# A change to a kernel

A Trainium2 kernel in Tile. Each change is traced through the code before it is run; then its result is given, and at the end why.

## The inputs

From the reference program:

~~~python
D_MODEL = 1024
BATCH = 1
SEQ = 1024
DEPTH = 2
GRID_W = 64
CTX_LEN = 256
D_FF = 4 * D_MODEL
NORM_EPS = 1e-6
ROPE_THETA = 10000.0
Q_BLOCK = 128
N_MOD = 6
MLA_HEADS = 8
MLA_Q_RANK = 256
MLA_KV_RANK = 128
MLA_NOPE = 64
MLA_ROPE = 32
MLA_V = 64
ML_HEADS = 4
ML_DK = 128
ML_DV = 128
ML_CONV = 3
ML_CHUNK = 128
ML_F_BIAS_LO = 3.0
ML_F_BIAS_HI = 6.0
GQA_HEADS = 8
GQA_KV_HEADS = 2
GQA_GROUP = GQA_HEADS // GQA_KV_HEADS
GQA_DH = 128
N_GATES = 4 * ML_HEADS
EVEN_WIDTHS = (MLA_Q_RANK, MLA_KV_RANK, MLA_ROPE, 2 * ML_HEADS * ML_DK, ML_HEADS * ML_DV, ML_HEADS * ML_DV, N_GATES)
EVEN_SPLITS = tuple(int(s) for s in np.cumsum(EVEN_WIDTHS)[:-1])
EVEN_IN = sum(EVEN_WIDTHS)
EVEN_MIX = MLA_HEADS * MLA_V + ML_HEADS * ML_DV
ODD_SPLITS = (GQA_HEADS * GQA_DH, (GQA_HEADS + GQA_KV_HEADS) * GQA_DH)
ODD_IN = (GQA_HEADS + 2 * GQA_KV_HEADS) * GQA_DH
ODD_MIX = GQA_HEADS * GQA_DH
kernel_name = 'hybrid_mla_mlstm_gqa_dit_block'
_first_inputs = setup_inputs
~~~

The reference program's inputs, by name, type and shape:

~~~text
x: float32 [1, 1024, 1024]
c: float32 [1, 1024]
ctx: float32 [1, 256, 1024]
c_ctx: float32 [1024]
l0_ada_w: float32 [1024, 6144]
l0_ada_b: float32 [6144]
l0_norm1: float32 [1024]
l0_w_in: float32 [1024, 2480]
l0_mla_q_norm: float32 [256]
l0_mla_w_uq: float32 [256, 768]
l0_mla_kv_norm: float32 [128]
l0_mla_w_ukv: float32 [128, 1024]
l0_ml_conv: float32 [3, 1024]
l0_ml_gate_b: float32 [16]
l0_ml_head_norm: float32 [512]
l0_w_out: float32 [1024, 1024]
l0_norm2: float32 [1024]
l0_w1: float32 [1024, 4096]
l0_w2: float32 [4096, 1024]
l1_ada_w: float32 [1024, 6144]
l1_ada_b: float32 [6144]
l1_norm1: float32 [1024]
l1_w_in: float32 [1024, 1536]
l1_q_norm: float32 [128]
l1_k_norm: float32 [128]
l1_w_out: float32 [1024, 1024]
l1_norm2: float32 [1024]
l1_w1: float32 [1024, 4096]
l1_w2: float32 [4096, 1024]
final_norm: float32 [1024]
~~~

## The kernel

This version passes the check below. Parts that the changes do not touch are left out, as marked.

~~~python
import math
from contextlib import ExitStack
import numpy as np
import concourse.bass as bass
import concourse.tile as tile
from concourse import mybir
from concourse._compat import with_exitstack
F32 = mybir.dt.float32
F32R = mybir.dt.float32r
AF = mybir.ActivationFunctionType
OP = mybir.AluOpType
AX = mybir.AxisListType
PSUM = bass.MemoryType.PSUM
DRAM = bass.MemoryType.DRAM
P = 128
# ... lines 16 to 19 left out
T = CTX + SEQ
NTT = T // P
# ... lines 22 to 39 left out
def body(ctx: ExitStack, tc: tile.TileContext, a, out, dbg=None, mark=lambda label: None):
    nc = tc.nc
    act, dve, pool, pe = nc.scalar, nc.vector, nc.gpsimd, nc.tensor
    def load(dst, src):
        nc.sync.dma_start(dst, src)
    def dump(name, ap):
        if dbg is not None and name in dbg:
            pool.dma_start(dbg[name], ap)
    consts = ctx.enter_context(tc.tile_pool(name="consts", bufs=1))
    dram = ctx.enter_context(tc.tile_pool(name="dram", bufs=1, space=DRAM))
    actp = ctx.enter_context(tc.tile_pool(name="actp", bufs=1, reuse_waits="tile"))
    ident = consts.tile([P, P], F32, name="ident")
    load(ident, a["ident"])
# ... lines 53 to 73 left out
        pe.matmul(ps, whi, xhi, start=start, stop=False)
        pe.matmul(ps, whi, xlo, start=False, stop=False)
        pe.matmul(ps, wlo, xhi, start=False, stop=stop)
    def split_w(raw, hi, lo, eng_hi=act, eng_lo=pool):
        if eng_hi is act:
            act.copy(hi, raw)
        else:
            eng_hi.tensor_copy(hi, raw)
        eng_lo.tensor_tensor(lo, raw, hi.bitcast(F32), op=OP.subtract)
    def adaln(*args, **kw):
        for _ in adaln_steps(*args, **kw):
            pass
    def adaln_small(L, g, psp, tmpp):
        w = a[f"l{L}_ada_w"]
        ps = psp.tile([P, 512], F32, name="ps_ada", tag="N", bufs=2)
        for k in range(KT):
            raw = [tmpp.tile([P, 512], F32, name="ada_raw", tag=t, bufs=n)
                   for t, n in (("sq", 2), ("sq", 2), ("acc", 1), ("rs", 1))]
            for j in range(4):
                load(raw[j], w[k * P:(k + 1) * P, g * 2048 + j * 512:g * 2048 + (j + 1) * 512])
            yield
            for j in range(4):
                pe.matmul(ps[32 * j:32 * j + 32, :], cs[:, k, :], raw[j], start=(k == 0), stop=(k == KT - 1))
        adaln_end(L, g, ps, psp.tile([P, 4, P], F32, name="pt_ada", tag="N", bufs=2), tmpp, "sq")
        yield
    def adaln_steps(L, g, rawp, psp, tmpp, ptag, araw=None, stag="ada_sb"):
        w = a[f"l{L}_ada_w"]
# ... lines 101 to 108 stand in the diff
                              start=(k == 0), stop=(k == KT - 1))
            yield
        adaln_end(L, g, ps, psp.tile([P, 4, P], F32, name="pt_ada", tag=ptag), tmpp, stag)
    def adaln_first(rawp, psp):
        w = a["l0_ada_w"].rearrange("p (w e c) -> p w e c", w=6, e=2)
        raws = {}
        def fetch(e, k):
            raws[e, k] = rawp.tile([P, 2, 512], F32, name="ada_raw", tag="ada_raw")
            load(raws[e, k], w[k * P:(k + 1) * P, 0:2, e, :])
        def mm(e, k, ps):
            for j in range(4):
                pe.matmul(ps[32 * j:32 * j + 32, :], cs[:, k, :], raws[e, k][:, j // 2, (j % 2) * 256:(j % 2) * 256 + 256],
                          start=(k == 0), stop=(k == KT - 1))
        def end(e, ps):
            sb = rawp.tile([P, 1024], F32, name="ada_sb", tag="ada_raw")[:, 0:256]
            act.copy(sb, ps)
            pt = psp.tile([P, 2, P], F32, name="pt_ada", tag="ada")
            for i in range(2):
                pe.transpose(pt[:, i, :], sb[:, i * P:(i + 1) * P], ident)
            ptv = pt.rearrange("p i (w q c) -> p w q i c", w=2, q=2)
# ... lines 129 to 132 left out
            for r in (1, 0):
# ... lines 134 to 137 left out
                dve.scalar_tensor_tensor(t[:, r, o:o + 4], m[:, 8 + o:12 + o], 1.0, V("l0_norm1")[:, o:o + 4],
                                         op0=OP.add, op1=OP.mult)
        return fetch, mm, end
    def adaln_end(L, g, ps, pt, tmpp, stag):
        sb = (tmpp.tile([P, 1024], F32, name="ada_sb", tag=stag)[:, 0:512] if stag == "ada_raw"
              else tmpp.tile([P, 512], F32, name="ada_sb", tag=stag, bufs=2))
        act.copy(sb, ps)
        for i in range(4):
            pe.transpose(pt[:, i, :], sb[:, i * P:(i + 1) * P], ident)
        ptv = pt.rearrange("p i (j c) -> p j i c", j=4)
# ... lines 148 to 152 left out
    def coef(L, which):
        gname, ci = (f"l{L}_norm1", 1) if which == 1 else (f"l{L}_norm2", 4)
        t = consts.tile([P, 2, 8], F32, name=f"coef{L}{which}")
        for r in range(2):
            dve.scalar_tensor_tensor(t[:, r, :], mods[L][:, r, ci * 8:ci * 8 + 8], 1.0, V(gname),
                                     op0=OP.add, op1=OP.mult)
# ... lines 159 to 168 left out
    class Slots:
        def __init__(self):
            self.n = {"w_hi": 0, "w_lo": 0}
        def tile(self, shape, dt, name, tag):
            u = self.n[tag] % 2
            self.n[tag] += 1
            return actp.tile(shape, dt, name=name, tag=f"act_{tag[2:]}{u}0")
    def split_half(src, hi, lo, rawp, eng_lo=pool):
        raw = rawp.tile([P, 512], F32, name="raw", tag="raw")
        n = 1
        for d in src.shape[1:]:
            n *= d
        r = raw[:, :n]
        if len(src.shape) == 3:
            r = r.rearrange("p (k c) -> p k c", k=src.shape[1])
        load(r, src)
        split_w(r, hi, lo, eng_lo=eng_lo)
    def load_wmov(src, c0, n, wp, rawp, pairs=(0, 1, 2, 3), got=None):
        sv = src.rearrange("(k p) c -> p k c", p=P)
        his, los = got if got is not None else ([], [])
        for j in pairs:
            hi = wp.tile([P, 2, 512], F32R, name="w_hi", tag="w_hi")
            lo = wp.tile([P, 2, 512], F32R, name="w_lo", tag="w_lo")
            for i in range(2):
                split_half(sv[:, 2 * j + i, c0:c0 + n], hi[:, i, :n], lo[:, i, :n], rawp, eng_lo=pool if i else dve)
            his.append(hi)
            los.append(lo)
        return his, los
    def load_w256(src, c0, wp, rawp):
        sv = src.rearrange("(k p) c -> p k c", p=P)
        his, los = [], []
        for j in range(2):
            hi = wp.tile([P, 4, 256], F32R, name="w_hi", tag="w_hi")
            lo = wp.tile([P, 4, 256], F32R, name="w_lo", tag="w_lo")
            for i in range(2):
                ks = slice(2 * i, 2 * i + 2)
                split_half(sv[:, 4 * j + 2 * i:4 * j + 2 * i + 2, c0:c0 + 256], hi[:, ks, :], lo[:, ks, :], rawp,
                           eng_lo=pool if i else dve)
            his.append(hi)
            los.append(lo)
        return his, los
    def load_wsta(src, wp, rawp, eng_lo=None):
        hi = wp.tile([P, KT, P], F32R, name="w_hi", tag="w_hi")
        lo = wp.tile([P, KT, P], F32R, name="w_lo", tag="w_lo")
        for i in range(2):
            ks = slice(4 * i, 4 * i + 4)
            split_half(src[:, ks, :], hi[:, ks, :], lo[:, ks, :], rawp, eng_lo=eng_lo or (pool if i else dve))
        return hi, lo
    def rsqrt(y, v, w):
        act.activation(y, v, AF.Ln)
        act.activation(y, y, AF.Exp, scale=-0.5)
        dve.tensor_tensor(w, y, y, op=OP.mult)
        dve.scalar_tensor_tensor(w, v, -0.5, w, op0=OP.mult, op1=OP.mult)
        dve.scalar_tensor_tensor(y, w, 1.5, y, op0=OP.add, op1=OP.mult)
    def rstd_small(y, ss, n, pool_):
        v = pool_.tile(list(ss.shape), F32, name="rsv")
        w = pool_.tile(list(ss.shape), F32, name="rsw")
        dve.tensor_scalar(v, ss, 1.0 / n, EPS, op0=OP.mult, op1=OP.add)
        rsqrt(y, v, w)
    def rstd_block(xk, n, psp, tmpp, ptag="N", adder=dve):
# ... lines 229 to 237 left out
        ps = psp.tile([P, 512], F32, name="ps_sum", tag=ptag)
# ... lines 239 to 242 left out
        act.activation(v[:, :n], ps[:, :n], AF.Identity, bias=epsc, scale=1.0 / D)
        rsqrt(rs[:, :n], v[:, :n], w[:, :n])
        return rs
    class Norm:
# ... lines 247 to 249 left out
        def sq(self, k):
# ... lines 251 to 253 left out
            if self.adder is pe:
                self.squares(1)
                self.sqs.append((k, sq))
# ... lines 257 to 264 left out
        def squares(self, most):
            while self.sqs and most:
                k, sq = self.sqs.pop(0)
# ... lines 268 to 271 left out
        def total(self):
            n, tmpp = self.n, self.tmpp
            if self.adder is pe:
# ... lines 275 to 282 left out
            act.activation(v[:, :n], ps[:, :n], AF.Identity, bias=epsc, scale=1.0 / D)
            rsqrt(self.rs[:, :n], v[:, :n], w[:, :n])
        def out(self, k, t0, cA, cB, A, lo_eng=dve):
# ... lines 286 to 288 left out
            dve.scalar_tensor_tensor(u[:, :n], self.xk(k), cA[:, k:k + 1], self.rs[:, :n], op0=OP.mult, op1=OP.mult)
            act.activation(hi, u[:, :n], AF.Identity, bias=cB[:, k:k + 1])
            if lo_eng is dve:
                dve.scalar_tensor_tensor(lo, u[:, :n], cB[:, k:k + 1], hi.bitcast(F32), op0=OP.add, op1=OP.subtract)
            else:
                act.activation(u[:, :n], u[:, :n], AF.Identity, bias=cB[:, k:k + 1])
                pool.tensor_tensor(lo, u[:, :n], hi.bitcast(F32), op=OP.subtract)
    class Queue:
        def __init__(self):
            self.q = []
        def put(self, *fns):
            self.q.extend(fns)
        def step(self, n=1):
            for _ in range(min(n, len(self.q))):
                self.q.pop(0)()
        def drain(self):
            self.step(len(self.q))
    class Act:
        def __init__(self, what, halves=(0, 1), blks=(0, 1, 2)):
            self.h = {}
            for u in halves:
                for b in blks:
                    for part in ("hi", "lo"):
                        self.h[part, u, b] = actp.tile([P, 4, BLK_ALL[b][1]], F32R, name=f"{what}_{part}{u}{b}",
                                                       tag=f"act_{part}{u}{b}")
        def at(self, part, k, t0, n):
            b = blk_of(t0)
            o = t0 - BLK_ALL[b][0]
            t = self.h[part, k // 4, b]
            assert o + n <= BLK_ALL[b][1]
            return t[:, k % 4, o:o + n]
        def hi(self, k, t0, n):
            return self.at("hi", k, t0, n)
        def lo(self, k, t0, n):
            return self.at("lo", k, t0, n)
        def half(self, part, u, t0, n):
            b = blk_of(t0)
            o = t0 - BLK_ALL[b][0]
            return self.h[part, u, b][:, :, o:o + n]
    def dump_act(name, A):
        if dbg is not None and name in dbg:
# ... lines 330 to 339 left out
    H1 = Act("hA")
    mid = ExitStack()
    lv = mid.enter_context(tc.tile_pool(name="lv", bufs=1, side="right", reuse_waits="tile"))
# ... lines 343 to 346 left out
    misc = lv.tile([P, NTT, 416], F32, name="misc")
# ... lines 348 to 352 left out
    psp = sm.enter_context(tc.tile_pool(name="psP", bufs=3, space=PSUM, reuse_waits="tile"))
    def p_misc(tts):
        for tt in tts:
            ps = psp.tile([P, 512], F32, name="ps_m", tag="A")
            token_proj(H1, tt, w_misc, ps[:, :432])
            act.copy(misc[:, tt, :], ps[:, :416])
            act.copy(gat[:, tt, :], ps[:, 416:432])
    with ExitStack() as s:
        rawp = s.enter_context(tc.tile_pool(name="ada_rawp", bufs=8, reuse_waits="tile"))
# ... lines 362 to 379 left out
        fetch, mm, end = adaln_first(rawp, nps)
# ... lines 381 to 386 left out
        ps = [nps.tile([P, 256], F32, name="ps_ada", tag="ada") for e in range(2)]
# ... lines 388 to 392 left out
        nm.append(x_norm(1))
# ... lines 394 to 406 left out
        nm.append(x_norm(2))
        mark("p_misc")
        for i in range(4):
            p_misc((2 * i,))
            if i < 3:
                nm[i + 2].total()
                if i < 2:
                    nm.append(x_norm(i + 3))
# ... lines 415 to 419 left out
    with ExitStack() as s:
        s.enter_context(sm)
        tmpp = s.enter_context(tc.tile_pool(name="w0tmp", bufs=2, reuse_waits="tile"))
# ... lines 423 to 437 left out
        for c0 in range(0, NTT, 4):
# ... lines 439 to 441 left out
            for i in range(n):
                pe.transpose(pf[:, i, :], gpad[:, c0 + i, :], ident)
                pe.transpose(pb[:, i, :], gpad[:, SIG[c0 + i], :], jmat)
            sl = slice(c0 * P, (c0 + n) * P)
            pfv = pf.rearrange("p i t -> p (i t)")[:, :n * P]
            pbv = pb.rearrange("p i t -> p (i t)")[:, :n * P]
            act.copy(GI[0:4, sl], pfv[0:4])
            dve.tensor_copy(GF[0:4, sl], pfv[64:68])
            act.copy(GI[32:36, sl], pbv[32:36])
# ... lines 451 to 459 left out
        dve.scalar_tensor_tensor(t1, GF, -1.0, GF, op0=OP.mult, op1=OP.min)
# ... lines 461 to 465 left out
        dve.scalar_tensor_tensor(GF, GF, 0.0, t1, op0=OP.min, op1=OP.subtract)
# ... lines 467 to 470 left out
        dve.tensor_tensor_scan(b, reset, GF, 0.0, op0=OP.mult, op1=OP.add)
# ... lines 472 to 476 left out
        dve.tensor_tensor(QA[0:64, :], gi, b, op=OP.subtract)
        dve.tensor_tensor(b, b, mx[:, 1:T + 1], op=OP.subtract)
        act.copy(QA[64:128, :], b)
        act.activation(QB[0:64, :], mx[:, 1:T + 1], AF.Exp, scale=-1.0)
        mprev = ch(mx[:, 0:T])[:, :, 0:1]
        nMe = ch(b)[:, :, P - 1:P]
        dve.tensor_tensor(ch(t1), ch(b), mprev.to_broadcast([64, NTT, P]), op=OP.add)
        act.activation(QB[64:128, :], t1, AF.Exp, bias=lnsc[0:64])
        dve.tensor_tensor(ch(GF), ch(QA[0:64, :]), nMe.to_broadcast([64, NTT, P]), op=OP.add)
# ... lines 486 to 490 left out
        selv = ident[0:64, 0:64].rearrange("p (a b) -> p a b", b=32)[:, :, 0:4]
        for c in range(NTT):
            dve.tensor_scalar(d2[:, c], selv, d1[:, c, :], None, op0=OP.mult)
# ... lines 494 to 499 left out
        for c in range(NTT):
            pq = gps.tile([P, 3, P], F32, name="pq", tag="pf")
            for i, q in enumerate((QA, QB, GI)):
                pe.transpose(pq[:, i, :], q[:, c * P:(c + 1) * P], ident)
            for d in range(2):
                src = pq.rearrange("p i (u w) -> p i u w", u=2)[:, :, :, 32 * d:32 * d + 4]
                dst = (col[:, 0, c] if d == 0 else colb[:, c]).rearrange("p (i u) h -> p i u h", u=2)
                dve.tensor_copy(dst, src)
# ... lines 508 to 510 left out
        for d in range(2):
# ... lines 512 to 514 left out
            pe.transpose(pr[0:80, :], cr, ident)
            rw = gp.tile([P, P], F32, name="rows", bufs=2)
            act.copy(rw[0:80, :], pr[0:80, :])
# ... lines 518 to 521 left out
        for tt in range(NTT):
            for i, (c0, n) in enumerate(((0, 256), (256, 128))):
                sq = lp.tile([P, 256], F32, name="msq", bufs=2)
                act.activation(sq[:, :n], misc[:, tt, c0:c0 + n], AF.Square, accum_out=lst[:, tt, i:i + 1])
        for i, n in enumerate((256, 128)):
            rstd_small(lrs[:, :, i], lst[:, :, i], n, lp)
        for tt in range(NTT):
            for i, (c0, n) in enumerate(((0, 256), (256, 128))):
                mv = misc[:, tt, c0:c0 + n]
                dve.tensor_scalar(mv, mv, lrs[:, tt, i:i + 1], None, op0=OP.mult)
        ckt = lp.tile([P, 2, NTT, 16], F32, name="ckt", bufs=1)
        load(ckt, a["tab_kpe"])
        x0, x1 = misc[:, :, 384:400], misc[:, :, 400:416]
        kt_ = [lp.tile([P, NTT, 16], F32, name=f"kpt{i}", bufs=1) for i in range(4)]
        for i, (xx, c) in enumerate(((x0, 0), (x1, 1), (x1, 0), (x0, 1))):
            pool.tensor_tensor(kt_[i], xx, ckt[:, c], op=OP.mult)
        pool.tensor_tensor(x0, kt_[0], kt_[1], op=OP.subtract)
# ... lines 539 to 542 left out
        load(hn, a["l0_ml_head_norm"].rearrange("(o f) -> o f", o=1).to_broadcast([P, 512]))
        for tt in range(NTT):
# ... lines 545 to 548 left out
            dve.tensor_tensor(og, og, hn, op=OP.mult)
# ... lines 550 to 557 left out
    with ExitStack() as s:
        psp = s.enter_context(tc.tile_pool(name="psP2", bufs=3, space=PSUM, reuse_waits="tile"))
        tmpp = s.enter_context(tc.tile_pool(name="w0tmp2", bufs=1, reuse_waits="tile"))
        mark("p_qk")
        cvo = VEC["conv"][0]
        for ft in range(8):
            fhi, flo = load_wsta(a["w0_qk"][ft], w0p, w0raw)
            pre = tmpp.tile([P, T + 4], F32, name="pre", tag="pre", bufs=1)
            for c in (0, 257, 258, T + 3):
                pool.memset(pre[:, c:c + 1], 0.0)
            for (t0, n, r) in BLK_ALL:
# ... lines 569 to 573 left out
                act.copy(pre[:, o:o + n], ps[:, :n])
            for (t0, n, o) in ((0, 256, 1), (256, 1024, 259)):
                dst = qk[:, ft, t0:t0 + n]
                w = [vec[:, cvo + ft * 3 + j:cvo + ft * 3 + j + 1] for j in range(3)]
                dve.tensor_scalar(dst, pre[:, o:o + n], w[1], None, op0=OP.mult)
                dve.scalar_tensor_tensor(dst, pre[:, o - 1:o - 1 + n], w[0], dst, op0=OP.mult, op1=OP.add)
                dve.scalar_tensor_tensor(dst, pre[:, o + 1:o + 1 + n], w[2], dst, op0=OP.mult, op1=OP.add)
                last_silu = act.activation(dst, dst, AF.Silu)
        mark("p_v")
        table_after(last_silu)
        w = load_wmov(a["w0_v"], 0, 512, w0p, w0raw)
        for tt in range(NTT):
            ps = psp.tile([P, 512], F32, name="ps_v", tag="A")
            token_proj(H1, tt, w, ps)
            act.copy(vaug[:, tt, :, 0:128], ps.rearrange("p (h e) -> p h e", h=4))
    w0s.close()
    dump("misc", misc)
    dump("qk", qk)
    dump("vaug", vaug)
    mark("mlstm")
    mix = Act("mix", halves=(1,))
    with ExitStack() as s:
        mp = s.enter_context(tc.tile_pool(name="mlw", bufs=1, reuse_waits="tile"))
        masks = mp.tile([P, 2, P], F32, name="masks")
        load(masks, a["masks"])
# ... lines 599 to 605 stand in the diff
        C = [mp.tile([P, 4, 129], F32, name=f"C{d}") for d in range(2)]
        mps = s.enter_context(tc.tile_pool(name="mps", bufs=1, space=PSUM, reuse_waits="tile"))
        visited = set()
        def decays(c, d):
            cl = col[:, d, c]
            src = rows_d[d, c * 8:c * 8 + 8].rearrange("(o q h) t -> o q h t", o=1, q=2)
            bd = wk_.tile([P, 4, P], F32, name="bd", bufs=3)
            load(bd, src[:, 0].to_broadcast([P, 4, P]))
            bq = None
            if c > 0:
                bq = wk_.tile([P, 4, P], F32, name="bq", bufs=3)
                load(bq, src[:, 1].to_broadcast([P, 4, P]))
            Dm = wk_.tile([P, 4, P], F32, name="Dm", bufs=3)
            for h in range(4):
                dve.scalar_tensor_tensor(Dm[:, h, :], bd[:, h, :], cl[:, 0, h:h + 1], masks[:, d, :],
                                         op0=OP.add, op1=OP.min)
            act.activation(Dm, Dm, AF.Exp, bias=lnsc)
            return Dm, bq
        def intra(c, d, Dm, bq):
            n = c if d == 0 else SIG[c]
            tsl = slice(n * P, (n + 1) * P)
            cl = col[:, d, c]
            pS = mps.tile([P, 4, P], F32, name="pS", tag="S")
            for h in range(4):
                pe.matmul(pS[:, h, :], qk[:, 4 + h, tsl], qk[:, h, tsl], start=True, stop=True)
            St = wk_.tile([P, 4, P], F32, name="St")
            dve.tensor_tensor(St, pS, Dm, op=OP.mult)
            qs = wk = None
            if c > 0:
                qs = wk_.tile([P, 4, P], F32, name="qs")
                pool.tensor_tensor(qs, bq, qk[:, 0:4, tsl], op=OP.mult)
            if c < NTT - 1:
                pk = mps.tile([P, 4, P], F32, name="pk", tag="pk")
                for h in range(4):
                    pe.transpose(pk[:, h, :], qk[:, 4 + h, tsl], ident)
                wk = wk_.tile([P, 4, P], F32, name="wk")
                for h in range(4):
                    act.activation(wk[:, h, :], pk[:, h, :], AF.Copy, scale=cl[:, 4, h:h + 1])
            return St, qs, wk
        def mstep(c, d, St, qs, wk):
# ... lines 646 to 657 left out
            if c < NTT - 1:
                for u in range(2):
# ... lines 660 to 662 left out
                    ups.append(up)
            for u, up in enumerate(ups):
                for h in (2 * u, 2 * u + 1):
                    if c == 0:
                        dve.tensor_copy(C[d][:, h, :], up[:, h % 2, :])
                    else:
                        dve.scalar_tensor_tensor(C[d][:, h, :], C[d][:, h, :], dec[:, c, d, h:h + 1],
                                                 up[:, h % 2, :], op0=OP.mult, op1=OP.add)
# ... lines 671 to 674 left out
            for h in range(4):
                src = num[h // 2][:, h % 2, 0:128]
                if first:
                    act.activation(hb(n)[:, h, :], src, AF.Copy, scale=dn[:, h:h + 1])
                else:
                    dve.scalar_tensor_tensor(hb(n)[:, h, :], src, dn[:, h:h + 1], hb(n)[:, h, :],
                                             op0=OP.mult, op1=OP.add)
            return None if first else n
        def readout(n):
# ... lines 684 to 692 left out
            pool.tensor_tensor(y, y, rr.unsqueeze(2).to_broadcast([P, 4, P]), op=OP.mult)
            pool.tensor_tensor(y, y, og.rearrange("p (h e) -> p h e", h=4), op=OP.mult)
            return n, y
        def readout_t(n, y, psp, tag, bufs):
            py = psp.tile([P, 4, P], F32, name="py", tag=tag, bufs=bufs)
            for h in range(4):
                pe.transpose(py[:, h, :], y[:, h, :], ident)
            mh, ml = mix.half("hi", 1, n * P, P), mix.half("lo", 1, n * P, P)
            act.copy(mh, py)
            dve.tensor_tensor(ml, py, mh.bitcast(F32), op=OP.subtract)
        ada = (x for L, g in ((0, 1), (0, 2))
               for x in adaln_steps(L, g, None, mps, wk_, "ada", araw))
        steps = [(c, d) for c in range(NTT) for d in range(2)]
        dcy = [decays(*steps[0]), decays(*steps[1])]
        ahead, done, outs = intra(*steps[0], *dcy.pop(0)), [], []
        for i, (c, d) in enumerate(steps):
            cur = ahead
            if i + 1 < len(steps):
                ahead = intra(*steps[i + 1], *dcy.pop(0))
            if i + 2 < len(steps):
                dcy.append(decays(*steps[i + 2]))
            n = mstep(c, d, *cur)
            if done:
                outs.append(readout(done.pop()))
                while len(outs) > 2:
                    readout_t(*outs.pop(0), mps, "bc", 1)
            if n is not None:
                done.append(n)
            next(ada, None)
        outs.append(readout(done.pop()))
        assert next(ada, None) is None
        coef(0, 2)
    mlx.close()
    dump("mods", mods[0])
    dump("mods1", mods[1])
    def attn_pools(s):
        spp = s.enter_context(tc.tile_pool(name="attp", bufs=4, reuse_waits="tile"))
        sp = s.enter_context(tc.tile_pool(name="att", bufs=1, reuse_waits="tile"))
        ps = s.enter_context(tc.tile_pool(name="attps", bufs=1, space=PSUM, reuse_waits="tile"))
        return sp, spp, ps
    def rsums(sp, sm, rsum):
        if sm.shape[-1] > 1:
            tot = sp.tile([P, 2], F32, name="tot", bufs=2)
            dve.tensor_reduce(tot, sm, axis=AX.X, op=OP.add)
# ... lines 737 to 743 stand in the diff
        def plan(u, ta):
            nk = nk_of(u)
            ch = [(0, 256)] if nk == 256 else [(1024, 256), (0, 512), (512, 512)]
            m = len(ch)
            S = {}
            def open_():
                S["mx"] = sp.tile([P, 2, 3], F32, name="mxs", bufs=3)
                S["nm"] = sp.tile([P, 2], F32, name="nm", bufs=3)
                S["sm"] = sp.tile([P, 2, 3], F32, name="sm", bufs=3)
                S["q"] = q_of(u)
                S["k"] = k_of(u)
                sb = ps.tile([P, 2, 256], F32, name="sb", tag="S", bufs=7)
                for qi in range(2):
                    S[qi, 0] = sb[:, qi, :]
                    mm(qi, 0)
                if m == 1:
                    dve.tensor_reduce(S["nm"], sb, axis=AX.X, op=OP.max, negate=True)
                else:
                    dve.tensor_reduce(S["mx"][:, :, 0], sb, axis=AX.X, op=OP.max)
            def mm(qi, i):
                k0, n = ch[i]
                qh, ql = S["q"]
                kh, kl = S["k"]
                mm3(S[qi, i], qh[:, qi * P:(qi + 1) * P], ql[:, qi * P:(qi + 1) * P], kh[:, k0:k0 + n],
                    kl[:, k0:k0 + n], True, True)
            def piece(qi, i):
                S[qi, i] = ps.tile([P, 512], F32, name="st", tag="S", bufs=7)
                mm(qi, i)
                dve.tensor_reduce(S["mx"][:, qi, i:i + 1], S[qi, i], axis=AX.X, op=OP.max)
                if i == m - 1:
                    dve.tensor_reduce(S["nm"][:, qi:qi + 1], S["mx"][:, qi, 0:m], axis=AX.X, op=OP.max, negate=True)
            def ex(qi, i):
                if i == 0:
                    S["p", qi] = spp.tile([P, T], F32, name="pt")
                k0, n = ch[i]
                act.activation(S["p", qi][:, k0:k0 + n], S[qi, i], AF.Exp, bias=S["nm"][:, qi:qi + 1],
                               accum_out=S["sm"][:, qi, i:i + 1])
            nkt = nk // P
            ng = nkt // 2
            def tr(g):
                tp = ps.tile([P, 2, 256], F32, name="tp", tag="S", bufs=7)
                for kk in range(2):
                    for qi in range(2):
                        kt = 2 * g + kk
                        pe.transpose(tp[:, kk, qi * P:(qi + 1) * P], S["p", qi][:, kt * P:(kt + 1) * P], ident)
                hi = sp.tile([P, 2, 256], F32R, name="phi", bufs=2)
                lo = sp.tile([P, 2, 256], F32R, name="plo", bufs=2)
                act.copy(hi, tp)
                dve.tensor_tensor(lo, tp, hi.bitcast(F32), op=OP.subtract)
                S["g", g] = (hi, lo)
            def pv(g):
                if g == 0:
                    S["o"] = ps.tile([P, 256], F32, name="o", tag="O", bufs=1)
                hi, lo = S.pop(("g", g))
                for kk in range(2):
                    ops = v_of(u, 2 * g + kk)
# ... lines 800 to 810 stand in the diff
                end = ta + 1
                tb = ta + 3
            else:
                for j, (qi, i) in enumerate(((0, 1), (0, 2), (1, 1), (1, 2))):
                    put(ta + 1 + j, 1, lambda qi=qi, i=i: piece(qi, i))
                for qi in range(2):
                    for i in range(3):
                        put(ta + 3 + 2 * qi + i // 2, 3, lambda qi=qi, i=i: ex(qi, i))
# ... lines 819 to 824 stand in the diff
            tb = max(tb, tb_free)
            for g in range(ng):
                put(tb + g, 0, lambda tr=tr, g=g: tr(g))
                put(tb + g + 1, 2, lambda pv=pv, g=g: pv(g))
            put(tb + ng, 4, lambda u=u, S=S: post(u, S["o"], S["sm"][:, :, 0:(1 if nk_of(u) == 256 else 3)]))
            tb_free = tb + ng
            ta = max(end, tb_free - 7)
        for t in sorted(at):
            for _, _, fn in sorted(at[t], key=lambda x: (x[0], x[1])):
                fn()
    with ExitStack() as s:
        mp = s.enter_context(tc.tile_pool(name="mla", bufs=1, reuse_waits="tile"))
        lat = mp.tile([P, 3, 2, T], F32R, name="lat")
        kop = [mp.tile([P, 2, T], F32R, name=f"kop{i}") for i in range(2)]
        sp, spp, ps = attn_pools(s)
        wp = s.enter_context(tc.tile_pool(name="mlaw", bufs=1, reuse_waits="tile"))
        st_ = {}
        def q_weights(h):
            if h == 8:
                return
            wq = wp.tile([P, 2, P], F32, name="uq_raw")
            load(wq, a["w0_uq"][h])
            whi = wp.tile([P, 2, P], F32R, name="uq_hi")
            wlo = wp.tile([P, 2, P], F32R, name="uq_lo")
            split_w(wq, whi, wlo)
            st_["w", h] = (whi, wlo)
        units = [(h, t0) for h in range(8) for t0 in range(0, T, 256)]
        def tab_slice(i):
            if i < len(units):
                t0 = units[i][1]
                st_["tab", i] = wp.tile([P, 256], F32, name="tab")
                load(st_["tab", i], a["tab_mla"][units[i][0] % 2, :, t0:t0 + 256])
        wr = spp.tile([P, 2, 8, 64], F32, name="ukv_raw", tag="pt")
        load(wr, a["w0_ukv"])
        uhi = mp.tile([P, 2, 8, 64], F32R, name="ukv_hi")
        ulo = mp.tile([P, 2, 8, 64], F32R, name="ukv_lo")
        split_w(wr, uhi, ulo)
# ... lines 862 to 890 stand in the diff
        rsm = mp.tile([P, NTT, 8], F32, name="rsm")
        def fresh_keys(u):
            h = u[0]
            for (k0, n, r) in BLK_ALL:
                pk = ps.tile([P, 512], F32, name="pkn", tag="S", bufs=7)
                wh, wl = [w[:, 0, h:h + 2, :].rearrange("p h e -> p (h e)") for w in (uhi, ulo)]
                mm3(pk[:, :n], wh, wl, lat[:, 2, 0, k0:k0 + n], lat[:, 2, 1, k0:k0 + n], True, True)
                for i in range(2):
                    o = slice(64 * i, 64 * i + 64)
                    act.copy(kop[i][o, 0, k0:k0 + n], pk[o, :n])
                    dve.tensor_tensor(kop[i][o, 1, k0:k0 + n], pk[o, :n], kop[i][o, 0, k0:k0 + n].bitcast(F32),
                                      op=OP.subtract)
        def pre(u):
            h, t0 = u
            whi, wlo = st_["w", h]
            n = 256
            pq = ps.tile([P, n], F32, name="pq_", tag="S", bufs=7)
            for k in range(2):
                mm3(pq, whi[:, k, :], wlo[:, k, :], lat[:, k, 0, t0:t0 + n], lat[:, k, 1, t0:t0 + n], k == 0, k == 1)
            qf = sp.tile([P, n], F32, name="qf")
            dve.tensor_tensor(qf, pq, st_.pop(("tab", units.index(u))), op=OP.mult)
            tab_slice(units.index(u) + 1)
            if t0 == T - 256:
                q_weights(h + 1)
            qhi = sp.tile([P, n], F32R, name="qhi", bufs=2)
            qlo = sp.tile([P, n], F32R, name="qlo", bufs=2)
            act.copy(qhi, qf)
            pool.tensor_tensor(qlo, qf, qhi.bitcast(F32), op=OP.subtract)
            st_[u] = (qhi, qlo)
        def values(h):
            vt = mp.tile([P, NTT, 4, P], F32R, name="vt", tag="vt")
            st_["v"] = vt
            for tt in range(NTT):
                pv_ = ps.tile([P, 4, 64], F32, name="pv_", tag="S", bufs=7)
                tsl = slice(tt * P, (tt + 1) * P)
                pvf = pv_.rearrange("p h e -> p (h e)")
                vw = [w[:, 1, h:h + 4, :].rearrange("p h e -> p (h e)") for w in (uhi, ulo)]
                mm3(pvf, lat[:, 2, 0, tsl], lat[:, 2, 1, tsl], vw[0], vw[1], True, True)
                act.copy(vt[:, tt, :, 0:64], pv_)
                dve.tensor_tensor(vt[:, tt, :, 64:128], pv_, vt[:, tt, :, 0:64].bitcast(F32), op=OP.subtract)
        def v_of(u, kt):
# ... lines 932 to 934 left out
            vt = st_["v"]
            return [(vt[:, kt, h % 4, :], 0), (vt[:, kt, h % 4, :], 1)]
        def post(u, o, sm):
            h, t0 = u
            if h % 2 == 0 and t0 == 0:
                st_["o"] = mp.tile([P, T], F32, name="op_", tag="op_", bufs=1)
            op_ = st_["o"]
            rsums(sp, sm, rsm[:, t0 // P:t0 // P + 2, h])
            cs_ = slice(t0, t0 + 256)
            th = sp.tile([P, 256], F32, name="oth")
            mine, other = (slice(0, 64), slice(64, 128)) if h % 2 == 0 else (slice(64, 128), slice(0, 64))
            act.copy(th[mine], o[other])
            dve.tensor_tensor(op_[mine, cs_], o[mine], th[mine], op=OP.add)
            if h % 2 == 1:
                pr = ps.tile([P, 2, P], F32, name="pr", tag="S", bufs=7)
                for v in range(2):
                    ex = sp.tile([P, 2, 64], F32, name="ex", bufs=2)
                    dve.tensor_copy(ex, rsm[:, t0 // P + v, h - 1:h + 1].unsqueeze(2).to_broadcast([P, 2, 64]))
                    pe.transpose(pr[:, v, :], ex.rearrange("p a b -> p (a b)"), ident)
                of = sp.tile([P, 256], F32, name="of")
                dve.tensor_tensor(of, op_[:, cs_], pr.rearrange("p u t -> p (u t)"), op=OP.mult)
                hi, lo = mix.hi(h // 2, t0, 256), mix.lo(h // 2, t0, 256)
# ... lines 957 to 963 stand in the diff
        tp = s.enter_context(tc.tile_pool(name="ft", bufs=2, side=side, reuse_waits="tile"))
        wA = (Slots() if side == "right" else
              s.enter_context(tc.tile_pool(name="wA", bufs=2, side=side, reuse_waits="tile")))
        rawp = s.enter_context(tc.tile_pool(name="fraw", bufs=4, side=side, reuse_waits="tile"))
        return s, tp, wA, rawp
    def finish(L, M, x_src, blk_ids, wout, w1, w2, pools, before_last, tail, after, behind, aside=()):
        mark(f"wout{L}")
        tp, wA, rawp = pools
        cA, cB = coefA[(L, 2)], mods[L][:, :, 24:32]
        blks = [(b, *BLK_ALL[b]) for b in blk_ids]
        b, t0, n, r = blks[-1]
        cut = blks[:-1] + [(b, t0, n // 2, r), (b, t0 + n // 2, n // 2, r)]
        bg = Queue()
        with ExitStack() as s:
            psp = s.enter_context(tc.tile_pool(name="psF", bufs=3, space=PSUM, reuse_waits="tile"))
            ws = [load_wsta(wout[0], wA, rawp)]
            xp = s.enter_context(tc.tile_pool(name="xTp", bufs=1, side="right" if L else "left", reuse_waits="tile"))
# ... lines 981 to 985 left out
            H = Act.__new__(Act)
            H.h = {}
            def norm_tail(nm, b, t0, n, r):
                def total():
                    if t0 == BLK_ALL[b][0]:
                        H.h.update(Act(f"hF{L}", blks=(b,)).h)
                    nm.total()
                bg.put(total, *[lambda k=k: nm.out(k, t0, cA[:, r, :], cB[:, r, :], H) for k in range(KT)])
            with ExitStack() as s1:
                wp = s1.enter_context(tc.tile_pool(name="wop", bufs=6, reuse_waits="tile"))
                for ft in range(1, 8):
                    ws.append(load_wsta(wout[ft], wA if ft < 2 else wp, rawp))
                    if ft in (3, 5) and ft // 2 < len(blk_ids):
                        x_src(xb[blk_ids[ft // 2]], blk_ids[ft // 2])
                for b, t0, n, r in cut:
                    x = xk(b, t0, n)
                    nm = Norm(x, n, psp, tp, adder=dve)
                    for ft in range(8):
# ... lines 1004 to 1008 left out
                        dve.scalar_tensor_tensor(x(ft), p[:, :n], mods[L][:, r, 16 + ft:17 + ft], x(ft),
                                                 op0=OP.mult, op1=OP.add)
# ... lines 1011 to 1016 left out
            wp = hs2.enter_context(tc.tile_pool(name="fw2", bufs=2, reuse_waits="tile"))
            hp2 = hs.enter_context(tc.tile_pool(name="fh2", bufs=1, side="left" if L else "right", reuse_waits="tile"))
            F, wa = {}, {}
            def phA_load(f):
                wa[f] = load_wsta(w1[f], wA, rawp, eng_lo=pool)
                bhi = wp.tile([P, D], F32R, name="w2_hi")
                blo = wp.tile([P, D], F32R, name="w2_lo")
                for i in range(2):
                    cs_ = slice(512 * i, 512 * i + 512)
                    split_half(w2[f * P:(f + 1) * P, cs_], bhi[:, cs_], blo[:, cs_], rawp)
# ... lines 1027 to 1030 left out
            def phA_mm(f, blks):
                ahi, alo = wa[f]
                _, _, ghi, glo = F[f]
                for (b, t0, n, r) in blks:
# ... lines 1035 to 1042 left out
                    dve.tensor_tensor(glo[:, t0:t0 + n], t[:, :n], ghi[:, t0:t0 + n].bitcast(F32), op=OP.subtract)
# ... lines 1044 to 1046 left out
            def phB1(fs, d, b, t0, n, r):
                p = psp.tile([P, 512], F32, name="p_b", tag="B")
                for f in fs:
                    bhi, blo, ghi, glo = F[f]
                    dsl = slice(d * P, (d + 1) * P)
# ... lines 1052 to 1054 left out
                dve.scalar_tensor_tensor(x, p[:, :n], mods[L][:, r, 40 + d:41 + d], x, op0=OP.mult, op1=OP.add)
# ... lines 1056 to 1066 left out
            for g in range(NF // 2):
# ... lines 1068 to 1076 left out
                else:
                    assert next(extra, None) is None
# ... lines 1079 to 1094 left out
    H = Act.__new__(Act)
    H.h = {}
    fs_, tp, wA, rawp = open_finish("left")
    ls1 = ExitStack()
    nx = {}
    def before_l1():
        coef(1, 1)
        coef(1, 2)
        nx["w"] = load_w256(a["l1_w_in"], 1280, wA, rawp)
        nx["v32"] = ls1.enter_context(tc.tile_pool(name="gqav", bufs=1, side="right", reuse_waits="tile")).tile(
            [P, NTT, 256], F32, name="v32")
    def after_l0(bg, nm, b, t0, n, r, xt):
        def total():
            H.h.update(Act("hB", blks=(b,)).h)
# ... lines 1109 to 1111 left out
        bg.put(total, *[lambda k=k: nm.out(k, t0, coefA[(1, 1)][:, r, :], mods[1][:, r, 0:8], H,
                                              pool if k % 2 else dve) for k in range(KT)])
    def gains(tb):
        gr = tb.tile([P, 2, P], F32, name="gr")
        load(gr[:, 0, :], a["l1_q_norm"].rearrange("(o f) -> o f", o=1).to_broadcast([P, P]))
        load(gr[:, 1, :], a["l1_k_norm"].rearrange("(o f) -> o f", o=1).to_broadcast([P, P]))
# ... lines 1118 to 1122 left out
    def tables(i, tt, gr, tmp):
# ... lines 1124 to 1129 left out
        for j in range(2):
            pool.tensor_tensor(t[:, 0, :, j, :], g4[:, :, j, :], c3, op=OP.mult)
            pool.tensor_tensor(t[:, 1, :, j, :], g4[:, :, 1 - j, :], s3, op=OP.mult)
        return t
    def rope(src, nh, t, dst):
        u = tp.tile([P, 4, P], F32, name="ru", tag="nu", bufs=2)
        w = tp.tile([P, 4, P], F32, name="rw_", tag="sq", bufs=2)
        cb = t[:, 0].rearrange("p a j f -> p (a j f)").unsqueeze(1).to_broadcast([P, nh, P])
        dve.tensor_tensor(u[:, :nh, :], src, cb, op=OP.mult)
        s4 = src.rearrange("p h (a j f) -> p h a j f", a=2, j=2)
# ... lines 1140 to 1142 left out
        for j in range(2):
            sb = t[:, 1, :, j, :].unsqueeze(1).to_broadcast([P, nh, 2, 32])
            dve.tensor_tensor(w4[:, :, :, j, :], s4[:, :, :, 1 - j, :], sb, op=OP.mult)
            pool.tensor_tensor(d4[:, :, :, j, :], u4[:, :, :, j, :], w4[:, :, :, j, :],
                               op=OP.subtract if j == 0 else OP.add)
    def kv_l1(bg, psp, xp):
# ... lines 1149 to 1151 left out
        with ExitStack() as s:
# ... lines 1153 to 1156 left out
            def values(tt):
                p = psp.tile([P, 512], F32, name="p_v", tag="A")
                token_proj(H, tt, nx["w"], p[:, :256])
                act.copy(nx["v32"][:, tt, :], p[:, :256])
                bg.step(3)
            def keys(tt):
# ... lines 1163 to 1167 left out
                if tt < 2:
                    dve.tensor_tensor(ktok, k3, gr[:, 1, :].unsqueeze(1).to_broadcast([P, 2, P]), op=OP.mult)
# ... lines 1170 to 1173 left out
                for h in range(2):
                    dve.tensor_scalar(ktok[:, h, :], ktok[:, h, :], krs[:, h:h + 1], None, op0=OP.mult)
                turn.append((tt, ktok))
                if len(turn) > 1:
                    turned(*turn.pop(0))
                bg.step(2)
            def turned(tt, ktok):
                pk = psp.tile([P, 512], F32, name="p_kt", tag="B")[:, :256].rearrange("p (h e) -> p h e", h=2)
                for h in range(2):
                    pe.transpose(pk[:, h, :], ktok[:, h, :], ident)
                tsl = slice(tt * P, (tt + 1) * P)
                act.copy(kT[:, :, 0, tsl], pk)
                dve.tensor_tensor(kT[:, :, 1, tsl], pk, kT[:, :, 0, tsl].bitcast(F32), op=OP.subtract)
            turn = []
            for tt in range(6):
                values(tt)
                if tt == 2:
                    wk = xp.tile([P, 2, KT, 256], F32R, name="wk", tag="xT1")
                    for i in range(4):
                        ks = slice(2 * i, 2 * i + 2)
                        split_half(a["l1_w_in"].rearrange("(k p) c -> p k c", p=P)[:, ks, 1024:1280], wk[:, 0, ks, :],
                                   wk[:, 1, ks, :], rawp, eng_lo=pool if i % 2 else dve)
            for tt in range(NTT):
                keys(tt)
            for tt in range(6, NTT):
                values(tt)
                if turn:
                    turned(*turn.pop(0))
            bg.drain()
    def x_input(dst, b):
        t0, n, r = BLK_ALL[b]
        load(dst, xt_d[:, :, t0:t0 + n])
    finish(0, mix, x_input, (0, 1, 2), a["w0_out"], a["w0_1"], a["l0_w2"], (tp, wA, rawp), before_l1, False, after_l0,
           kv_l1, ((1, 0), (1, 1), (1, 2)))
    v32, kT = nx["v32"], nx["kT"]
    with ExitStack() as s:
        gp = s.enter_context(tc.tile_pool(name="gqaq", bufs=1, side="right", reuse_waits="tile"))
        qtok = gp.tile([P, 8, 8, P], F32, name="qtok")
        with ExitStack() as s1:
# ... lines 1213 to 1215 left out
            psp = s1.enter_context(tc.tile_pool(name="psG", bufs=8, space=PSUM, reuse_waits="tile"))
# ... lines 1217 to 1219 left out
            for g in range(2):
                w = load_wmov(a["l1_w_in"], g * 512, 512, wA, rawp, (0, 1))
                w = load_wmov(a["l1_w_in"], g * 512, 512, w1x, rawp, (2, 3), w)
                for tt in range(8):
# ... lines 1224 to 1230 left out
                    dve.tensor_scalar(qrs, qrs, float(128 ** -0.5), None, op0=OP.mult)
                    qd = qtok[:, tt, 4 * g:4 * g + 4, :]
                    rope(q3, 4, tables(0, tt, gr, tmp), qd)
                    pool.tensor_tensor(qd, qd, qrs.unsqueeze(2).to_broadcast([P, 4, P]), op=OP.mult)
# ... lines 1235 to 1238 left out
        mix = Act("mixB", blks=(1, 2))
        sp, spp, ps = attn_pools(s)
        gp = s.enter_context(tc.tile_pool(name="gqa2", bufs=1, reuse_waits="tile"))
        rsm = gp.tile([P, 8, 8], F32, name="rsm1")
        st_ = {}
        def pre(u):
            h, t0 = u
            if t0 == 0 and h % 4 == 0:
                kv = h // 4
                vv = gp.tile([P, 2, NTT, P], F32R, name="vv", tag="vv", bufs=2)
                src = v32[:, :, kv * P:(kv + 1) * P]
                act.copy(vv[:, 0], src)
                pool.tensor_tensor(vv[:, 1], src, vv[:, 0].bitcast(F32), op=OP.subtract)
                st_["v", kv] = vv
            pq = ps.tile([P, 2, P], F32, name="pqt", tag="S", bufs=7)
            for v in range(2):
                pe.transpose(pq[:, v, :], qtok[:, t0 // P + v, h, :], ident)
            qhi = sp.tile([P, 256], F32R, name="qhi", bufs=3)
            qlo = sp.tile([P, 256], F32R, name="qlo", bufs=3)
            pqf = pq.rearrange("p u t -> p (u t)")
            act.copy(qhi, pqf)
            dve.tensor_tensor(qlo, pqf, qhi.bitcast(F32), op=OP.subtract)
            st_[u] = (qhi, qlo)
        def v_of(u, kt):
            vv = st_["v", u[0] // 4]
            return [(vv[:, 0, kt, :], 0), (vv[:, 0, kt, :], 1), (vv[:, 1, kt, :], 0)]
        def post(u, o, sm):
            h, t0 = u
            rsums(sp, sm, rsm[:, t0 // P:t0 // P + 2, h])
            pr = ps.tile([P, 2, P], F32, name="pr", tag="S", bufs=7)
            for v in range(2):
                pe.transpose(pr[:, v, :], rsm[:, t0 // P + v, h:h + 1].to_broadcast([P, P]), ident)
            rb = sp.tile([P, 256], F32, name="rb", bufs=1)
            act.copy(rb, pr.rearrange("p u t -> p (u t)"))
            of = sp.tile([P, 256], F32, name="of", bufs=2)
            dve.tensor_tensor(of, o, rb, op=OP.mult)
            hi, lo = mix.hi(h, CTX + t0, 256), mix.lo(h, CTX + t0, 256)
            act.copy(hi, of)
            pool.tensor_tensor(lo, of, hi.bitcast(F32), op=OP.subtract)
        attention(sp, spp, ps, [(h, t0) for h in range(8) for t0 in range(0, SEQ, 256)], lambda u: T, pre,
                  lambda u: st_.pop(u), lambda u: (kT[:, u[0] // 4, 0], kT[:, u[0] // 4, 1]), v_of, post)
    dump_act("mix1", mix)
    ls1.close()
    fs_, tp, wA, rawp = open_finish("right")
    def x_spilled(dst, b):
        t0, n, r = BLK_ALL[b]
# ... lines 1285 to 1309 left out
def _constants():
# ... lines 1311 to 1319 left out
    scale = f((64 + 32) ** -0.5)
# ... lines 1321 to 1384 left out
~~~

## The check

Each version is built for the chip and then run in the instruction-level simulator with its race detector on. The run must end, and the outputs must be finite and agree with the reference within bounds. A version can fail by a data race, a semaphore race, a deadlock, NaN or inf, wrong values, a read of memory that it has not written, or a refusal by the build. The simulator fills memory that was never written with NaN and refuses most reads of bytes that still belong to an earlier tile. Tile gives a tile its slot at its first write; tiles of one tag take their slots in the order in which the code first writes them, while other ready work may be reordered; a deadlock over slots is found when the kernel is built.

## Change 1, to the kernel above

~~~diff
--- before.py
+++ after.py
@@ -101,8 +101,11 @@
         ps = psp.tile([P, 512], F32, name="ps_ada", tag=ptag)
         for k in range(KT):
             for i in range(2):
-                raw = (rawp.tile([P, 1024], F32, name="ada_raw", tag="ada_raw") if rawp is not None
-                       else araw[k % 2][:, i * 1024:(i + 1) * 1024])
+                if rawp is not None:
+                    raw = rawp.tile([P, 1024], F32, name="ada_raw", tag="ada_raw")
+                else:
+                    raw = araw[0]
+                    araw.append(araw.pop(0))
                 load(raw, w[k * P:(k + 1) * P, g * 2048 + i * 1024:g * 2048 + (i + 1) * 1024])
                 for j in (2 * i, 2 * i + 1):
                     pe.matmul(ps[32 * j:32 * j + 32, :], cs[:, k, :], raw[:, (j % 2) * 512:(j % 2) * 512 + 512],
@@ -599,7 +602,8 @@
         wk_ = s.enter_context(tc.tile_pool(name="mwork", bufs=2, reuse_waits="tile"))
         hbt = [actp.tile([P, n // P, 4, P], F32, name=f"hb{b}", tag=f"act_hi0{b}")
                for b, (t0, n, r) in enumerate(BLK_ALL)]
-        araw = [actp.tile([P, 2048], F32, name=f"araw{i}", tag=f"act_lo0{i + 1}") for i in range(2)]
+        araw = [actp.tile([P, n, 1024], F32, name=f"araw{i}", tag=f"act_lo0{i}")[:, j, :]
+                for i, n in ((0, 1), (1, 2), (2, 2)) for j in range(n)]
         def hb(n):
             b = blk_of(n * P)
             return hbt[b][:, n - BLK_ALL[b][0] // P]
@@ -737,7 +741,7 @@
         else:
             tot = sm[:, :, 0]
         dve.reciprocal(rsum, tot)
-    def attention(sp, spp, ps, units, nk_of, pre, q_of, k_of, v_of, post, fresh_keys=None):
+    def attention(sp, spp, ps, units, nk_of, pre, q_of, k_of, v_of, post, fresh_keys=None, late=()):
         at = {}
         def put(t, order, fn):
             at.setdefault(t, []).append((order, len(at.setdefault(t, [])), fn))
@@ -800,11 +804,11 @@
                     for idx, (v, w) in enumerate(ops):
                         pe.matmul(S["o"], v, (hi if w == 0 else lo)[:, kk, :], start=(g == 0 and kk == 0 and idx == 0),
                                   stop=(g == ng - 1 and kk == 1 and idx == len(ops) - 1))
-            late = fresh_keys is not None and u[1] == 0 and u[0] % 2 == 0
+            new_keys = fresh_keys is not None and u[1] == 0 and u[0] % 2 == 0
             put(ta - (3 if fresh_keys else 2), -1, lambda: pre(u))
-            if late:
+            if new_keys:
                 put(ta, 1.5, lambda: fresh_keys(u))
-            put(ta, 2.5 if late else 1, open_)
+            put(ta, 2.5 if new_keys else 1, open_)
             if m == 1:
                 for qi in range(2):
                     put(ta + 1, 3, lambda qi=qi: ex(qi, 0))
@@ -819,6 +823,8 @@
                 end = ta + 5
                 tb = ta + 7
             return S, end, tb, ng, tr, pv
+        for t, fn in late:
+            put(t, 4, fn)
         ta, tb_free = 3, 0
         for u in units:
             S, end, tb, ng, tr, pv = plan(u, ta)
@@ -862,29 +868,29 @@
         q_weights(0)
         tab_slice(0)
         gq, gkv = V("q_norm"), V("kv_norm")
-        for t0 in range(0, NTT, 2):
-            pl = ps.tile([P, 4, P], F32, name="pl", tag="S", bufs=7)
-            pl2 = ps.tile([P, 4, P], F32, name="pl2", tag="S", bufs=7)
-            for u in range(2):
-                tt = t0 + u
-                pe.transpose(pl[:, u, :], misc[:, tt, 0:128], ident)
-                pe.transpose(pl[:, 2 + u, :], misc[:, tt, 128:256], ident)
-                pe.transpose(pl2[:, u, :], misc[:, tt, 256:384], ident)
-                pe.transpose(pl2[0:96, 2 + u, :], misc[:, tt, 320:416], ident)
-            tsl = slice(t0 * P, (t0 + 2) * P)
-            for i, (src, g) in enumerate(((pl[:, 0:2, :], gq[:, 0:1]), (pl[:, 2:4, :], gq[:, 1:2]),
-                                          (pl2[:, 0:2, :], gkv[:, 0:1]))):
-                src = src.rearrange("p u t -> p (u t)")
-                act.activation(lat[:, i, 0, tsl], src, AF.Copy, scale=g)
-                dve.scalar_tensor_tensor(lat[:, i, 1, tsl], src, g, lat[:, i, 0, tsl].bitcast(F32),
-                                         op0=OP.mult, op1=OP.subtract)
-            src = pl2[64:96, 2:4, :].rearrange("p u t -> p (u t)")
-            for kp, o in ((kop[0], 64), (kop[0], 96), (kop[1], 0), (kop[1], 32)):
-                act.copy(kp[o:o + 32, 0, tsl], src)
-                dve.tensor_tensor(kp[o:o + 32, 1, tsl], src, kop[0][64:96, 0, tsl].bitcast(F32), op=OP.subtract)
-        for n, y in outs:
-            readout_t(n, y, ps, "S", 7)
-        mix.h.update(Act("mix", halves=(0,)).h)
+        kx = spp.tile([P, NTT, 4, 32], F32, name="kx", tag="pt")
+        for t0, nt in ((0, 2), (2, 4), (6, 4)):
+            act.copy(kx[:, t0:t0 + nt], misc[:, t0:t0 + nt, 384:416].unsqueeze(2).to_broadcast([P, nt, 4, 32]))
+            tsl = slice(t0 * P, (t0 + nt) * P)
+            for i, g in ((0, gq[:, 0:1]), (1, gq[:, 1:2]), (2, gkv[:, 0:1]), (3, None)):
+                pl = ps.tile([P, 4, P], F32, name="pl", tag="S", bufs=7)
+                for u in range(nt):
+                    src = (misc[:, t0 + u, i * P:(i + 1) * P] if i < 3 else
+                           kx[:, t0 + u].rearrange("p r f -> p (r f)"))
+                    pe.transpose(pl[:, u, :], src, ident)
+                src = pl[:, 0:nt, :].rearrange("p u t -> p (u t)")
+                if i < 3:
+                    act.activation(lat[:, i, 0, tsl], src, AF.Copy, scale=g)
+                    dve.scalar_tensor_tensor(lat[:, i, 1, tsl], src, g, lat[:, i, 0, tsl].bitcast(F32),
+                                             op0=OP.mult, op1=OP.subtract)
+                else:
+                    for kp, o in ((kop[0], slice(64, 128)), (kop[1], slice(0, 64))):
+                        act.copy(kp[o, 0, tsl], src[o])
+                        dve.tensor_tensor(kp[o, 1, tsl], src[o], kp[o, 0, tsl].bitcast(F32), op=OP.subtract)
+        def mix_ready():
+            mix.h.update(Act("mix", halves=(0,)).h)
+        late = [(10 + 4 * i, lambda n=n, y=y: readout_t(n, y, ps, "S", 7)) for i, (n, y) in enumerate(outs)]
+        late.append((10 + 4 * len(outs), mix_ready))
         mark("mla")
         mid.close()
         mp = s.enter_context(tc.tile_pool(name="mla2", bufs=1, reuse_waits="tile"))
@@ -957,7 +963,7 @@
                 act.copy(hi, of)
                 pool.tensor_tensor(lo, of, hi.bitcast(F32), op=OP.subtract)
         attention(sp, spp, ps, units, lambda u: 256 if u[1] == 0 else T,
-                  pre, lambda u: st_.pop(u), lambda u: (kop[u[0] % 2][:, 0], kop[u[0] % 2][:, 1]), v_of, post, fresh_keys)
+                  pre, lambda u: st_.pop(u), lambda u: (kop[u[0] % 2][:, 0], kop[u[0] % 2][:, 1]), v_of, post, fresh_keys, late)
     dump_act("mix", mix)
     def open_finish(side):
         s = ExitStack()
~~~

### Trace

1. Hunks in order.
- `adaln_steps`: without `rawp`, a load goes to `araw[0]`, and the list is then rotated, in place of `araw[k % 2]` halves.
- `mlstm`: `araw` becomes a comprehension over `(0,1),(1,2),(2,2)` with an inner `for j in range(n)`, on tags `act_lo00`, `act_lo01`, `act_lo02` of `actp` (`bufs=1`).
- `attention`: new parameter `late`; the local flag is renamed `new_keys`; late entries are `put` at order 4.
- MLA latents: groups of (2, 4, 4) token tiles, one PSUM tile `pl` per operand, and a new `kx` in `spp` under tag `pt`.
- `readout_t` of the remaining outputs and the half-0 update of `mix` move into `late`; the call passes `late`.

2. Sizes for `araw`. `BLK_ALL` is used as (0,256), (256,512), (768,512), as the mLSTM ranges, `NTT` = 10 and the widths of `Act` suggest; its definition is left out. The `act_lo0b` slots of `Act` are then 4·256·4 = 4096 bytes and 4·512·4 = 8192 bytes twice. The new tiles are 1·1024·4 = 4096, and 2·1024·4 = 8192 twice. No slot grows. The last operand on these tags before mLSTM is H1, whose last reader is `token_proj` in p_v; the wait on tile release covers that.

3. How many tiles does the comprehension make? The expression evaluated per element is `actp.tile([P, n, 1024], F32, name=f"araw{i}", tag=f"act_lo0{i}")[:, j, :]`. It stands inside both `for` clauses, so the `tile` call runs once per (i, j), not once per i:
- element 0: tile A on `act_lo00`, slice 0
- element 1: tile B on `act_lo01`, slice 0
- element 2: tile C on `act_lo01`, slice 1
- element 3: tile D on `act_lo02`, slice 0
- element 4: tile E on `act_lo02`, slice 1

There are five separate tiles. B and C share a tag whose pool has `bufs=1`, and so do D and E. The disjoint slices do not help: a slot is granted to a whole tile.

4. Are B and C alive at once? `adaln_steps` runs k = 0..7 (KT = 1024/128), i = 0..1, so 16 loads per group and 32 in the two groups (0,1), (0,2). Each takes `araw[0]`, then `araw.append(araw.pop(0))`. By hand:
- load 0 (k=0, i=0): A
- load 1 (k=0, i=1): B, first write, takes the `act_lo01` slot
- load 2 (k=1, i=0): C, first write, needs the `act_lo01` slot
- load 3 (k=1, i=1): D; load 4 (k=2, i=0): E, needs D's slot
- load 5 (k=2, i=1): A again
- load 6 (k=3, i=0): B again, then 11, 16, 21, 26, 31
- load 7: C again.

B is released only after all its accessors, the last being load 31 and its matmuls. C's first write at load 2 must wait for that release.

5. Could the scheduler instead finish all of B's uses before C is first written, since ready work may be reordered? Load 6 feeds `pe.matmul(ps[32 * j:32 * j + 32, :], ...)` for k=3, j=0,1, with `start=False`. Those matmuls accumulate into the rows of `ps` that load 2's matmuls (k=1, j=0,1) also write, so they are ordered behind them as write after write. Load 2's matmuls read C. The chain is:
- C's first write waits for B's release;
- B's release waits for load 6's matmuls;
- load 6's matmuls wait for load 2's matmuls;
- load 2's matmuls wait for C's write.

The cycle closes on every schedule. D and E form a second one: E at load 4 (k=2, i=0) against D at load 8 (k=4, i=0), same rows of `ps`.

6. Does something break the cycle? `reuse_waits="tile"` on `actp` keeps one slot with `bufs=1`; it gives no second one. The tiles carry no `bufs=` of their own. A later tile object is also a new tile rather than a handle to the older one, as in `raw = [tmpp.tile(..., tag=t, bufs=n) ...]` of `adaln_small`, which asks for two "sq" tiles and names `bufs` 2 for them. On `act_lo01` and `act_lo02`, `araw` has two per tag and one slot.

Is the path really taken? `adaln_steps(L, g, None, mps, wk_, "ada", araw)` passes `rawp` as None, and `next(ada, None)` runs at each of the 20 mLSTM steps. Each k yields once, so load 2 is issued at the second `next`. Yes.

7. Generator mechanics. `araw` is a parameter, mutated and never rebound, so the name resolves. `raw` is [P, 1024], the load source is 1024 columns, and the matmul takes `(j % 2) * 512` onward, within bounds. No shape error stops the trace before scheduling.

8. `attention`. `late=()` defaults cleanly for the GQA call, and the old local is renamed everywhere in the printed lines, so the parameter is not shadowed. `put` is defined before the loop over `late`. Keys sort on (order, count) only, so functions are never compared.

9. `kx`: 10·4·32 = 1280 floats, equal to T, so the `pt` slot of `spp` is not enlarged; `wr` and `kx` take two of four slots. The copy's source is broadcast on a size-1 axis, legal for a read. Group 3 transposes 128 columns holding the 32 rope values four times, so `src[64:128]` and `src[0:64]` each hold two copies, the same contents as the old writes at 64, 96, 0 and 32. The subtraction now reads the `kop` rows written just before. Each has one PSUM input and one SBUF input on the same partitions. `pl` is [P,4,P] F32 = 2048 bytes, one bank. For nt=2, `pl[:, 0:2]` only is read, and only that was written. Tiles covered: 2+4+4 = 10.

10. Late readouts. Does `mix` half 0 exist when `post` first writes it? `outs` holds at most three entries, so `mix_ready` sits at 10+12 = 22. The first write is for h=1, after the five units of h=0. The PV spans take about 1, then 5 steps each, which puts that post past 30, so the update precedes it. The readouts write half 1, which `post` (h//2 below 4) does not touch. The y tiles are now read after `mid.close()`. The pool they come from is in lines left out, so that point stays open; it would be met only if the first cycle were not there.

11. Weighing. The slot cycle on `act_lo01` holds on every schedule and is met while the kernel is built, before any simulated instruction. The open point about y's pool ranks below it as merely possible. The forecast is that the build should report a deadlock: C's first load waits for B's slot while B's later loads depend on C's matmuls.

Verdict before the run: it deadlocks (chance of passing: 4 in 100).

### Result

The version deadlocked.

~~~text
DeadlockException: Deadlock detected!
Tile araw1_2659 (needed by I-2813, InstDMACopy from kernel.py::44) is waiting for a slot of tag 'act_lo01' of pool 'actp' (bufs=1); all of that tag's slots are held by araw1_2658.
Tile araw2_2661 (needed by I-2877, InstDMACopy from kernel.py::44) is waiting for a slot of tag 'act_lo02' of pool 'actp' (bufs=1); all of that tag's slots are held by araw2_2660.
If the tiles on a line above must be live at the same time, raise bufs= for their tag or give some of them another tag.
  line 1387, in kernel: with tile.TileContext(nc) as tc:
~~~

## Trying a fix

Steps 3 to 5 found this. In the message araw1_2659 is tile C, wanted by I-2813, and araw1_2658 is B; araw2_2661 is E, wanted by I-2877, and araw2_2660 is D. A repair must call tile() once per tag and slice that tile.

~~~diff
--- before.py
+++ after.py
@@ -603,6 +603,6 @@
         hbt = [actp.tile([P, n // P, 4, P], F32, name=f"hb{b}", tag=f"act_hi0{b}")
                for b, (t0, n, r) in enumerate(BLK_ALL)]
-        araw = [actp.tile([P, n, 1024], F32, name=f"araw{i}", tag=f"act_lo0{i}")[:, j, :]
-                for i, n in ((0, 1), (1, 2), (2, 2)) for j in range(n)]
+        arawt = [actp.tile([P, n, 1024], F32, name=f"araw{i}", tag=f"act_lo0{i}") for i, n in enumerate((1, 2, 2))]
+        araw = [arawt[i][:, j, :] for i, n in enumerate((1, 2, 2)) for j in range(n)]
         def hb(n):
             b = blk_of(n * P)
~~~

Three tiles now stand on three tags, so none waits for a sibling; the list still holds five slices of 1024 columns, and reuse of a slice waits for its own earlier matmuls. The slots need 4096, 8192 and 8192 bytes, as before. What the deadlock may have hidden is the late readouts: y is read after mid.close(), and its pool is not printed. That risk is moderate, since y likely lies in the hb tiles of actp. Chance of passing: 83 in 100.

The patched version passed the check.

The run confirms that three `araw` tiles, one per tag, remove the deadlock; the patched version was not run on a chip. The patch cures the fault, keeps the five-slice ring and gives up nothing of the change. "A repair must call tile() once per tag" is too strong: the message also offers a second slot or another tag, and neither was tried. The bytes of the `araw` tiles follow from the printed code, but that their slots need no more than before, and y's place in the `hb` tiles, rest on left-out lines; no run tested the late readouts alone.

## Why change 1 failed

The deciding rule comes from the code and the message: tiles of one tag share its slots, a slice is part of its whole tile, and with one slot the earlier tile must be finished with before the later one's first write. A ring whose later use of the earlier tile is ordered behind work that reads the later one, as the sums in `ps` make it here, can never satisfy this.

Before the change each `araw` tile had a tag that the other did not use, and the two halves of a tile were slices of that tile, so no tile waited for a sibling.

On a chip. The build stops while the instructions are being ordered, so no program exists and nothing reaches a chip.

The trace in hindsight. Steps 3 to 5 decided it: the tile count, the load sequence and the accumulation chain. The message confirms both pairs of tiles and the single slot. It does not name the matmuls, so the chain through `ps` is read from the code rather than shown.

Step 2 used a guessed `BLK_ALL`, whose definition is left out. Step 10 left open which pool holds y after `mid.close()`, since `readout` is partly left out. The patched version keeps the same late readouts and the same `kx` path, and the check found no fault in either. The step 10 doubt is therefore not a second fault under this check, though the pool remains unknown.

To carry over. When a comprehension or loop calls `pool.tile`, count how often the call itself runs for each tag and compare that with the tag's `bufs`. If the tiles are then used in rotation, check whether the earlier one is needed again by work that must come after the later one's first write.
